# Tree-attention kernel: block-row loads and matmul transposes for K in the later groups, with a new key-unit order, PSUM unit layout and mask codes

A Trainium2 kernel in Tile, reviewed for correctness before it was run.

## The reference

~~~python
import numpy as np
def setup_inputs():
    batch, heads, seq, dim = 8, 12, 512, 64
    depth = int(np.log2(seq))
    return {
        "Q": np.random.randn(batch, heads, seq, dim).astype(np.float32),
        "K": np.random.randn(batch, heads, seq, dim).astype(np.float32),
        "V": np.random.randn(batch, heads, seq, dim).astype(np.float32),
    }
def reference(Q: np.ndarray, K: np.ndarray, V: np.ndarray) -> np.ndarray:
    batch, heads, seq, dim = Q.shape
    scale = 1.0 / np.sqrt(dim)
    mask = np.zeros((seq, seq))
    for i in range(seq):
        mask[i, i] = 1
        parent = i
        while parent > 0:
            parent = (parent - 1) // 2
            mask[i, parent] = 1
    scores = np.einsum('bhqd,bhkd->bhqk', Q, K) * scale
    scores = scores + (1 - mask) * (-1e9)
    weights = np.exp(scores - np.max(scores, axis=-1, keepdims=True))
    weights = weights / (np.sum(weights, axis=-1, keepdims=True) + 1e-10)
    return np.einsum('bhqk,bhkd->bhqd', weights, V).astype(np.float32)
import numpy as _np_drawn
_drawn = setup_inputs
def setup_inputs():
    _np_drawn.random.seed(105976188)
    return _drawn()
~~~

## The kernel before

This version passed the check below.

~~~python
from contextlib import ExitStack
import numpy as np
import ml_dtypes
import concourse.bass as bass
import concourse.tile as tile
from concourse import bass_utils, mybir
from concourse._compat import with_exitstack
CODE = 2048.0
CODE_ROWS = 40
NOUT = 10
BEHIND = 64
LANES = 8
COARSE = range(4, 12)
BESIDE = {"K": range(3, 12), "Q": range(3, 12)}
UNITS = (
    ("A", 0), ("B", 0), ("L", 3), ("L", 1), ("A", 3), ("B", 3),
    ("T", 0), ("T", 3), ("T", 2), ("T", 1),
    ("A", 2), ("B", 2), ("L", 0), ("L", 2), ("A", 1), ("B", 1),
)
ROWS = {"T": 0, "L": 32, "A": 64, "B": 96}
TOP = 6
TILE2 = (0, 12, 10, 2)
SELF = (2, 3, 2, 3)
ORDER = (2, 0, 3, 1)
PLACE = (1, 3, 0, 2)
def _psum_unit(u):
    return 9 * (u % 2) + u // 2
def _slot_layout(t):
    found = sorted((_psum_unit(u), ROWS[kind]) for u, (kind, s) in enumerate(UNITS) if s == t)
    return [r for _, r in found], [u for u, _ in found]
def _nodes(u0):
    return np.concatenate(
        [4 * (ROWS[kind] + np.arange(32)) + t for kind, t in UNITS[u0:u0 + 4]]
    )
def _path(n):
    return [1.0 if c == "1" else -1.0 for c in bin(n + 1)[3:]]
def _mask_codes():
    k1 = np.zeros((64, 128), np.float32)
    q1 = np.zeros((64, 4, 128), np.float32)
    k2 = np.zeros((64, 128), np.float32)
    q2 = np.zeros((64, 4, 128), np.float32)
    def key(codes, row, bits, col, node):
        path = _path(node)
        assert len(path) <= bits
        codes[row:row + len(path), col] = np.array(path) * CODE
        codes[row + bits, col] = -len(path) * CODE
    def query(codes, row, bits, col, node):
        path = _path(node)[:bits]
        codes[(slice(row, row + len(path)),) + col] = path
        codes[(row + bits,) + col] = 1.0
    for c, node in enumerate(_nodes(TOP)):
        key(k1, 0, 7, c, node)
    for t in range(4):
        for c, node in enumerate(_nodes(TILE2[t])):
            key(k2, 10 * t, 9, c, node)
        for p in range(128):
            node = 4 * p + t
            query(q1, 0, 7, (PLACE[t], p), node)
            if p >= 32:
                query(q2, 10 * (SELF[t] if p < 64 else t), 9, (PLACE[t], p), node)
    return np.concatenate([k1, q1.reshape(64, -1), k2, q2.reshape(64, -1)], axis=1)
EYE = ((0, 1, 2), (2, 3, 2), (6, -2, -1), (0, 3, 2), (1, 2, 1))
def _eye_twice():
    return np.concatenate([np.eye(128, dtype=np.float32)] * 2, axis=1)
@with_exitstack
def kernel_body(
    ctx: ExitStack,
    tc: tile.TileContext,
    Q: bass.AP,
    K: bass.AP,
    V: bass.AP,
    out: bass.AP,
):
    nc = tc.nc
    B, H, S, D = Q.shape
    P = nc.NUM_PARTITIONS
    assert S == 512 and D == 64 and P == 128 and (B * H) % 4 == 0
    scale = float(1.0 / np.sqrt(D))
    NH = B * H
    NQ = NH // 4
    NP = 2 * NQ
    KB, VB = 8, 16
    GP = KB // 2
    assert NH % VB == 0
    fp32 = mybir.dt.float32
    bf16 = mybir.dt.bfloat16
    AF = mybir.ActivationFunctionType
    ALU = mybir.AluOpType
    Qr = Q.rearrange("b h (p t) d -> p (b h) (t d)", t=4)
    Kr = K.rearrange("b h (p t) d -> p (b h) (t d)", t=4)
    Vr = V.rearrange("b h (p t) d -> p (b h) (t d)", t=4)
    Qc = Q.rearrange("b h (p s) d -> (b h p) (s d)", s=16)
    Or = out.rearrange("b h (p t) d -> p (b h) (t d)", t=4)
    perm_dram = nc.inline_tensor(_eye_twice().astype(ml_dtypes.bfloat16), name="tree_eye")
    code_dram = nc.inline_tensor(
        _mask_codes()[0:CODE_ROWS].astype(ml_dtypes.bfloat16), name="tree_codes"
    )
    ctx.enter_context(tc.manual_schedule())
    consts = ctx.enter_context(tc.tile_pool(name="consts", bufs=1))
    loads = ctx.enter_context(tc.tile_pool(name="loads", bufs=3))
    beside = ctx.enter_context(tc.tile_pool(name="beside", bufs=2))
    vloads = ctx.enter_context(tc.tile_pool(name="vloads", bufs=3))
    work = ctx.enter_context(tc.tile_pool(name="work", bufs=2))
    etpool = ctx.enter_context(tc.tile_pool(name="etpool", bufs=3))
    small = ctx.enter_context(tc.tile_pool(name="small", bufs=4))
    opool = ctx.enter_context(tc.tile_pool(name="opool", bufs=NOUT))
    olast = ctx.enter_context(tc.tile_pool(name="olast", bufs=GP))
    psS = ctx.enter_context(tc.tile_pool(name="psS", bufs=1, space=bass.MemoryType.PSUM))
    psT = ctx.enter_context(tc.tile_pool(name="psT", bufs=1, space=bass.MemoryType.PSUM))
    psO = ctx.enter_context(tc.tile_pool(name="psO", bufs=1, space=bass.MemoryType.PSUM))
    ptile = consts.tile([P, 256], bf16)
    codes = consts.tile([P, 1280], bf16)
    qcoarse = consts.tile([P, 2, 4, 4, 32], bf16)
    first = {}
    for name, src in (("K", Kr), ("Q", Qr)):
        first[name] = olast.tile([P, 2, 4, D], fp32, name="ol")
    def first_load(eng, name, src):
        eng.dma_start(
            out=first[name][:, :, :, :].rearrange("p h t d -> p h (t d)"), in_=src[:, 0:2, :]
        )
    first_load(nc.sync, "K", Kr)
    nc.scalar.dma_start(out=ptile[:, :], in_=perm_dram.ap())
    first_load(nc.scalar, "Q", Qr)
    nc.sync.dma_start(out=codes[0:CODE_ROWS, :], in_=code_dram.ap())
    eye = ptile[:, 0:256]
    def eye_blocks(first, x, y):
        return bass.AP(
            eye.tensor, eye.offset + 32 * first,
            [list(eye.ap[0]), [32 * x, 2], [32 * y, 2], [1, 32]],
        )
    qperm, *perms = [eye_blocks(*e) for e in EYE]
    k1code = codes[:, 0:128]
    q1code = codes[:, 128:640]
    k2code = codes[:, 640:768]
    q2code = codes[:, 768:1280]
    idle = consts.tile([P, 512], bf16)
    nc.vector.memset(idle[:, :], 0.0)
    warm = small.tile([P, 1], fp32, name="warm")
    nc.vector.memset(warm[:, :], 0.0)
    nc.scalar.activation(out=warm[:, :], in_=warm[:, :], func=AF.Exp, scale=scale)
    nc.scalar.copy(out=codes[64:64 + CODE_ROWS, :], in_=codes[0:CODE_ROWS, :])
    NV = 2
    NE = 3
    vts, e2s = [], []
    for n in range(NE):
        e2_n = consts.tile([P, 2, 4, 128], bf16, name=f"e2_{n}")
        nc.vector.memset(e2_n[:, :, :, 0:32], 0.0)
        e2s.append(e2_n)
    for n in range(NV):
        vt_n = consts.tile([P, VB, 5, D + 2], bf16, name=f"vt{n}")
        nc.vector.memset(vt_n[:, :, :, D:D + 1], 1.0)
        vts.append(vt_n)
    def head(i, a):
        g, x = divmod(i, GP)
        return KB * g + GP * a + x if g in COARSE else 2 * i + a
    def code_order(rows):
        for n, code in enumerate((q1code, q2code)):
            src = code[rows:rows + CODE_ROWS, :].rearrange("r (t p x) -> r x t p", t=4, x=4)
            nc.gpsimd.tensor_copy(out=qcoarse[rows:rows + CODE_ROWS, n, :, :, :], in_=src)
    qsts, ksts, vsts = {}, {}, {}
    issued = {(name, h) for name in ("kst", "qst") for h in (0, 1)}
    qTs, kTs, kqps, obs, ets, ofs = {}, {}, {}, {}, {}, {}
    def load(kept, pool, name, size, src, h0, n):
        b = h0 // size
        issued.update((name, h) for h in range(h0, h0 + n))
        if b not in kept:
            kept[b] = pool.tile([P, size, 4, D], bf16, name=name)
        return nc.gpsimd.dma_start(
            out=kept[b][:, h0 % size:h0 % size + n, :, :].rearrange("p h t d -> p h (t d)"),
            in_=src[:, h0:h0 + n, :],
        )
    def load_k(h0, n):
        return load(ksts, loads, "kst", KB, Kr, h0, n)
    def load_q(h0, n):
        if h0 // KB not in COARSE:
            return load(qsts, loads, "qst", KB, Qr, h0, n)
        assert n == KB
        g = h0 // KB
        issued.update(("qst", h) for h in range(h0, h0 + n))
        qsts[g] = loads.tile([P, 2, 16, D], bf16, name="qst")
        return nc.gpsimd.dma_start(
            out=qsts[g][:, :, :, :].rearrange("p g s d -> p g (s d)"),
            in_=Qc[32 * h0:32 * (h0 + n), :].rearrange("(g r) c -> r g c", g=2),
        )
    def load_v(h0, n):
        return load(vsts, vloads, "vst", VB, Vr, h0, n)
    def spread(copy, o, part, h0, h1):
        vt, vst = vts[o % NV][:, :, :, :], vsts[o][:, :, :, :]
        assert all(("vst", VB * o + h) in issued for h in range(h0, h1))
        vt, vst = vt.bitcast(mybir.dt.uint32), vst.bitcast(mybir.dt.uint32)
        w = D // 2
        if part < 4:
            first, slot, step = ((2, 0, 3), (2, 2, -1), (1, 3, -3), (1, 1, 1))[part]
            src = vst[32:64, h0:h1, slot, :]
            src = bass.AP(
                src.tensor, src.offset, [list(src.ap[0]), list(src.ap[1]), [step * w, 2], [1, w]]
            )
            dst = vt[32 * part:32 * part + 32, h0:h1, first:first + 3:2, 0:w]
        elif part < 6:
            r = part - 4
            src = vst[64:128, h0:h1, r:3 + r:2, :]
            dst = vt[64 * r:64 * r + 64, h0:h1, 1 + r:4 + r:2, 0:w]
        else:
            j = part - 6
            src = vst[0:32, h0:h1, UNITS[TOP + j][1], :]
            dst = vt[32 * j:32 * j + 32, h0:h1, 0, 0:w]
        return copy(out=dst, in_=src)
    def spread_top(o, h0=0, h1=VB):
        for part in range(6, 10):
            spread(nc.gpsimd.tensor_copy, o, part, h0, h1)
        for part in (4, 5) if o > 2 else ():
            spread(nc.gpsimd.tensor_copy, o, part, h0, h1)
    besides = {}
    def lay_beside(copy, name, g):
        kept = (ksts if name == "K" else qsts)[g]
        to = besides[name, g] = beside.tile([P, GP, 4, 2, D], bf16, name=f"{name}beside")
        dst = to[:, :, :, :, :].bitcast(mybir.dt.uint32)
        src = kept[:, :, :, :].bitcast(mybir.dt.uint32)
        if g not in COARSE:
            src = src.rearrange("p (x a) t w -> p x t a w", a=2)
        elif name == "Q":
            src = src.rearrange("p a s w -> p s a w")
        else:
            src = src.rearrange("p (a x) t w -> p (x t) a w", a=2)
        if g in COARSE:
            dst = dst.rearrange("p x t a w -> p (x t) a w")
        copy(out=dst, in_=src)
    def lay_q(g):
        lay_beside(nc.gpsimd.tensor_copy, "Q", g)
    halves_of, every = [slice(64 * a, 64 * a + 64) for a in range(2)], slice(0, P)
    def turned(name, g, t, both, single):
        if g in BESIDE[name]:
            return [(every, both(besides[name, g]).rearrange("p a d -> p (a d)"))]
        return [(halves_of[a], single(a)) for a in range(2)]
    def transpose_one(dst, rows, units, src, perm):
        step = units[1] - units[0]
        if units[2] - units[1] == step:
            dst = dst[rows, units[0]:units[3] + 1:step, :]
        else:
            gap = units[2] - units[0]
            dst = dst[rows, units[0]:units[0] + 2 * gap, :].rearrange(
                "p (x y) c -> p x y c", x=2
            )[:, :, 0:2, :]
        nc.tensor.transpose(out=dst, in_=src, identity=perm)
    def transpose_keys(i, kqp, half):
        g, x = divmod(i, GP)
        assert all(("kst", head(i, a)) in issued for a in range(2))
        for t in range(4):
            for rows, src in turned(
                "K", g, t, lambda b: b[:, x, t, :, :], lambda a: ksts[g][:, head(i, a) % KB, t, :]
            ):
                transpose_one(kqp[:, half, :, :], rows, _slot_layout(t)[1], src, perms[t])
    def transpose_coarse(i):
        g, x = divmod(i, GP)
        kqps[i] = psT.tile([P, 2, 32, 32], bf16, name="kqp")
        if x < 2:
            for half in range(2):
                transpose_keys(GP * g + 2 * x + half, kqps[i], half)
            return
        assert all(("qst", h) in issued for h in range(KB * g, KB * g + KB))
        for half in range(2):
            for y, t in enumerate(ORDER):
                four = 2 * x - 4 + half
                for rows, src in turned(
                    "Q", g, t, lambda b: b[:, four, t, :, :], lambda a: qsts[g][:, a, 4 * four + t, :]
                ):
                    dst = kqps[i][rows, half, y:y + 4 * 4:4, :]
                    nc.tensor.transpose(out=dst, in_=src, identity=eye[:, 0:128])
    def transpose(i, halves=(0, 1)):
        g = i // GP
        if g in COARSE:
            return transpose_coarse(i)
        if 0 in halves:
            kqps[i] = psT.tile([P, 2, 32, 32], bf16, name="kqp")
            transpose_keys(i, kqps[i], 0)
        assert all(("qst", h) in issued for h in (2 * i, 2 * i + 1))
        for y, t in enumerate(ORDER if 1 in halves else ()):
            for rows, src in turned(
                "Q", g, t, lambda b: b[:, i % GP, t, :, :], lambda a: qsts[g][:, 2 * i % KB + a, t, :]
            ):
                units = [2 * y, 2 * y + 1, 2 * y + 9, 2 * y + 10]
                transpose_one(kqps[i][:, 1, :, :], rows, units, src, qperm)
    kqgs = {}
    def evac(i):
        g, x = divmod(i, GP)
        if x == 0:
            kqgs[g] = work.tile([P, GP, 2, 16, 32], bf16, name="kq")
        dst = kqgs[g][:, x, :, :, :]
        if g in COARSE:
            dst = kqgs[g][:, 2 * (x % 2):2 * (x % 2) + 2, x // 2, :, :]
        if g in COARSE and x >= 2:
            src = kqps[i][:, :, 0:16, :].rearrange("p k u c -> p k (u c)")
            return nc.vector.tensor_copy(out=dst.rearrange("p k u c -> p k (u c)"), in_=src)
        src = kqps[i][:, :, 0:18, :]
        src = bass.AP(
            src.tensor, src.offset,
            [list(src.ap[0]), [1024, 2], [32, 8], [9 * 32, 2], [1, 32]],
        )
        nc.vector.tensor_copy(
            out=dst.rearrange("p k (x y) c -> p k x y c", y=2), in_=src
        )
    def keys(i, a, u):
        g, x = divmod(i, GP)
        return kqgs[g][64 * a:64 * a + 64, x, 0, u:u + 4, :].rearrange("p u c -> p (u c)")
    def columns(g, whole, lo, hi):
        whole = whole.rearrange("p (x c) -> p x c", x=4)
        if g in COARSE:
            return whole[:, :, lo // 4:hi // 4]
        return whole.rearrange("p x c -> p (x c)")[:, lo:hi]
    def queries(i, a, lo, hi):
        g, x = divmod(i, GP)
        rows = slice(64 * a, 64 * a + 64)
        if g in COARSE:
            return kqgs[g][rows, :, 1, 4 * x:4 * x + 4, :].rearrange("p x t c -> p x (t c)")[
                :, :, lo // 4:hi // 4
            ]
        return kqgs[g][rows, x, 1, :, :].rearrange("p u c -> p (u c)")[:, lo:hi]
    def query_codes(i, a, n, lo, hi):
        g = i // GP
        rows = slice(64 * a, 64 * a + CODE_ROWS)
        if g in COARSE:
            whole = qcoarse[rows, n, :, :, :].rearrange("p x t c -> p (x t c)")
        else:
            whole = (q1code, q2code)[n][rows, :]
        return columns(g, whole, lo, hi)
    def scores1(i):
        g = i // GP
        sp = psS.tile([P, 2, 512], fp32, name="s1")
        for a in range(2):
            nc.tensor.matmul(
                out=columns(g, sp[:, a, :], 0, 512), lhsT=k1code[64 * a:64 * a + CODE_ROWS, :],
                rhs=query_codes(i, a, 0, 0, 512), start=True, stop=False,
            )
        for a in range(2):
            nc.tensor.matmul(
                out=columns(g, sp[:, a, :], 0, 512), lhsT=keys(i, a, TOP),
                rhs=queries(i, a, 0, 512), start=False, stop=True,
            )
        et = etpool.tile([P, 2, 4, 128], bf16, name="e1")
        if g in COARSE:
            dst = et[:, :, :, :].rearrange("p a t (c x) -> p a (t c) x", x=4)
            src = sp[:, :, :].rearrange("p a (x c) -> p a c x", x=4)
        else:
            dst = et[:, :, :, :].rearrange("p a t c -> p (a t c)")
            src = sp[:, :, :].rearrange("p a c -> p (a c)")
        nc.scalar.activation(out=dst, in_=src, func=AF.Exp, scale=scale)
        ets[i] = et
    def scores2(i):
        g = i // GP
        sp = psS.tile([P, 2, 4, 128], fp32, name="s2")
        flat = sp[:, :, :, :].rearrange("p a t c -> p a (t c)")
        for a in range(2):
            nc.tensor.matmul(
                out=columns(g, flat[:, a, :], 32, 512), lhsT=k2code[64 * a:64 * a + CODE_ROWS, :],
                rhs=query_codes(i, a, 1, 32, 512), start=True, stop=False,
            )
        for t, lo, hi in ((2, 32, 192), (0, 192, 256), (3, 288, 448), (1, 448, 512)):
            for a in range(2):
                nc.tensor.matmul(
                    out=columns(g, flat[:, a, :], lo, hi), lhsT=keys(i, a, TILE2[t]),
                    rhs=queries(i, a, lo, hi), start=False, stop=t == 1,
                )
        dst, src = e2s[i % NE][:, :, :, 32:128], sp[:, :, :, 32:128]
        if g in COARSE:
            src = sp[:, :, :, :].rearrange("p a x (t c) -> p a t c x", t=4)[:, :, :, 8:32, :]
            pieces = [
                (dst[:, a, :, :].rearrange("p t (c x) -> p t c x", x=4), src[:, a, :, :, :])
                for a in range(2)
            ]
        else:
            pieces = [
                (dst.rearrange("p a t c -> p (a t) c"), src.rearrange("p a t c -> p (a t) c"))
            ]
        for dst, src in pieces:
            nc.scalar.activation(out=dst, in_=src, func=AF.Exp, scale=scale)
    def values(i):
        if i < NP - 1:
            obs[i] = ob = psO.tile([P, 2, 512], fp32, name="ob")
        else:
            obs[i] = ob = psS.tile([P, 2, 512], fp32, name="s1")
        e1, e2, vt = ets[i], e2s[i % NE], vts[(2 * i // VB) % NV]
        def product(e, a, t, tile_v, lo=0, hi=128, **flags):
            nc.tensor.matmul(
                out=ob[lo:hi, a, 65 * t:65 * t + 65],
                lhsT=e[:, a, PLACE[t], lo:hi],
                rhs=vt[:, head(i, a) % VB, tile_v, 0:D + 1],
                **flags,
            )
        def halves(a):
            for t in (0, 1):
                product(e2, a, t, 1 + SELF[t], 0, 64, start=False, stop=t == 1)
                product(e2, a, t, 1 + t, 64, 128, start=False, stop=t == 1)
        for a in range(2):
            for t in range(4):
                product(e1, a, t, 0, start=t == 0, stop=False)
            for t in (2, 3):
                product(e2, a, t, 1 + t, start=False, stop=False)
            if i == NP - 1:
                halves(a)
        if i < NP - 1:
            for a in range(2):
                halves(a)
    def norm(i):
        g = i // GP
        if i >= NP - GP:
            ofs[i] = olast.tile([P, 2, 4, D], fp32, name="ol")
        elif i % GP == 0:
            ofs[g] = opool.tile([P, KB, 4, D], fp32, name="of")
        o4 = obs[i][:, :, 0:260].rearrange("p a (t c) -> p a t c", c=D + 1)
        rec = small.tile([P, 2, 4, 1], fp32, name="rec")
        first, last = head(i, 0) % KB, head(i, 1) % KB
        for a, n in ((0, 2),) if i < NP - 1 else ((0, 1), (1, 1)):
            nc.vector.reciprocal(out=rec[:, a:a + n, :, :], in_=o4[:, a:a + n, :, D:D + 1])
            if i >= NP - GP:
                dst = ofs[i][:, a:a + n, :, :]
            elif n == 2:
                dst = ofs[g][:, first:last + 1:last - first, :, :]
            nc.vector.tensor_tensor(
                out=dst,
                in0=o4[:, a:a + n, :, 0:D],
                in1=rec[:, a:a + n, :, :].to_broadcast([P, n, 4, D]),
                op=ALU.mult,
            )
    def store(eng, q, h0=0, n=4):
        h = 4 * q + h0
        return eng.dma_start(
            out=Or[:, h:h + n, :],
            in_=ofs[h // KB][:, h % KB:h % KB + n, :, :].rearrange("p h t d -> p h (t d)"),
        )
    def store_pair(eng, i, a=0, n=2):
        h0, h1 = head(i, 0), head(i, 1)
        heads = slice(h0, h1 + 1, h1 - h0) if n == 2 else slice(head(i, a), head(i, a) + 1)
        return eng.dma_start(
            out=Or[:, heads, :],
            in_=ofs[i][:, a:a + n, :, :].rearrange("p h t d -> p h (t d)"),
        )
    def pool_program():
        Q_BEFORE = {
            3: (code_order, 0), 4: (load_k, 6 * KB, KB), 5: (spread_top, 3, 0, KB), 6: (spread_top, 3, KB, VB),
            9: (spread_top, 4, KB, VB), 10: (spread_top, 5, KB, VB),
        }
        ops = [
            (load_k, 2, 2), (load_q, 2, 2), (load_v, 0, 8), (load_k, 4, 4),
            (load_q, 4, 2), (load_q, 6, 2), (load_k, 8, 4), (load_k, 12, 2),
            (load_q, 8, 4), (load_v, 8, 8), (load_k, 14, 2), (load_q, 12, 4),
            (load_q, 16, 8), (load_v, 16, 2), (load_k, 16, 4), (load_v, 18, 2),
            (load_v, 20, 4), (load_k, 20, 4), (load_v, 24, 8), (load_q, 24, 8),
            (load_k, 24, 8), (load_k, 32, 4), (load_k, 36, 4), (spread_top, 1, 0, KB),
            (load_v, 32, 8), (load_q, 32, 8), (code_order, 0), (load_k, 40, 8),
            (code_order, 64), (spread_top, 1, KB, VB),
        ]
        stored = 0
        for h in range(40, NH, KB):
            if h == 40:
                ops += [(load_v, h, KB), (load_q, h, KB)]
            else:
                ops += [(load_k, h, KB), (load_q, h, KB)]
            if h + KB < NH:
                ops.append((load_v, h + KB, KB))
            if h % VB == KB:
                ops.append((spread_top, h // VB, 0, KB))
            elif h >= 48:
                ops.append((spread_top, h // VB - 1, KB, VB))
            while 4 * stored + 4 + BEHIND <= h + KB:
                ops.append((store, nc.gpsimd, stored))
                stored += 1
        ops.append((spread_top, NH // VB - 1, KB, VB))
        ops += [(store, nc.gpsimd, q) for q in range(stored, NQ - 2)]
        ops += [(store_pair, nc.gpsimd, i) for i in (NP - 4, NP - 3)]
        for g in BESIDE["Q"]:
            if g in Q_BEFORE:
                ops.insert(ops.index(Q_BEFORE[g]), (lay_q, g))
                continue
            moved = [n for n, op in enumerate(ops) if op[0] in (load_k, load_q, load_v, store, store_pair)]
            at = moved.index(ops.index((load_q, KB * g, KB))) + LANES
            ops.insert(moved[at] + 1, (lay_q, g))
        return ops
    def ready(op, i):
        f, args = op[0], op[1:]
        if f in (load_k, load_q):
            g = args[0] // KB - 3
            name = "K" if f is load_k else "Q"
            return (name, g) in besides if g in BESIDE[name] else done >= GP * (g + 1)
        if f is code_order:
            return True
        if f is lay_q:
            return done >= GP * (args[0] - 1)
        if f is load_v:
            return 2 * i >= args[0] + args[1] - 3 * VB
        if f is spread_top:
            return 2 * i >= VB * (args[0] + 1 - NV)
        if f is store_pair:
            return i > args[1]
        return i >= GP * (args[1] // 2 + 1)
    BY_VECTOR = {
        0: [(0, 0, 0, 8), (0, 7, 0, 8), (0, 2, 0, 8), (0, 6, 0, 8), (0, 9, 0, 4), (0, 3, 0, 8), (0, 8, 4, 8)],
        1: [(0, 4, 4, 8)],
        2: [(0, 1, 4, 8), (0, 4, 8, 16)],
        3: [(0, 5, 8, 16)],
        4: [(0, 7, 8, 16), (0, 3, 8, 16), (0, 0, 8, 16)],
        6: [(1, 1, 0, 8)],
        7: [(1, 5, 0, 8)],
        8: [(1, 0, 0, 8), (1, 3, 0, 8)],
        9: [(1, 1, 8, 16)],
        10: [(1, 3, 8, 16)],
        11: [(1, 0, 8, 16)],
        13: [(2, 2, 0, 8)],
        14: [(2, 3, 0, 8)],
        15: [(2, 0, 0, 8)],
        16: [(2, 4, 0, 8)],
        17: [(2, 2, 8, 16)],
        18: [(2, 3, 8, 16)],
        19: [(2, 0, 8, 16)],
    }
    BY_SCALAR = {
        0: [(0, 8, 0, 4), (0, 1, 0, 4), (0, 4, 0, 4), (0, 5, 0, 8)],
        2: [(0, 9, 4, 8)],
        3: [(0, 1, 8, 12), (0, 9, 8, 16)],
        4: [(0, 8, 8, 16), (0, 2, 8, 16), (0, 6, 8, 12)],
        5: [(0, 6, 12, 16)],
        6: [(0, 1, 12, 16)],
        7: [(1, 4, 0, 8), (1, 2, 0, 8)],
        10: [(1, 2, 8, 16)],
        11: [(1, 4, 8, 16)],
        12: [(1, 5, 8, 16)],
        13: [(2, 1, 0, 8)],
        14: [(2, 5, 0, 8)],
        17: [(2, 1, 8, 16)],
        18: [(2, 5, 8, 16)],
        19: [(2, 4, 8, 16)],
    }
    STEADY_VECTOR = {0: 0, 1: 1, 2: 2, 3: 3}
    STEADY_SCALAR = {}
    def spread_by(copy, table, steady, i):
        todo = list(table.get(i, []))
        for lead, h0 in ((4, 0), (0, 8)):
            o, j = divmod(i + lead, 8)
            if o >= 3 and o < NH // VB and j in steady:
                todo.append((o, steady[j], h0, h0 + 8))
        for args in todo:
            spread(copy, *args)
    program = pool_program()
    def pool(i):
        while program and ready(program[0], i):
            op = program.pop(0)
            op[0](*op[1:])
    def spin(name, n):
        pool, shape = (psS, [P, 2, 512]) if name == "s1" else (psO, [P, 2, 512])
        tile = pool.tile(shape, fp32, name=name)
        for _ in range(n):
            nc.tensor.matmul(
                out=tile[:, 0, :], lhsT=idle[:, 0:128], rhs=idle[:, :], start=True, stop=True
            )
    def lay_k(i):
        for g in BESIDE["K"]:
            if i == K_TURN.get(g, GP * g - 5):
                lay_beside(nc.vector.tensor_copy, "K", g)
    spin("s1", 9)
    for kept, name, src in ((ksts, "kst", "K"), (qsts, "qst", "Q")):
        kept[0] = loads.tile([P, KB, 4, D], bf16, name=name)
        nc.vector.tensor_copy(out=kept[0][:, 0:2, :, :], in_=first[src][:, :, :, :])
    TWICE = (12, 13, 14)
    K_TURN = {3: 10, 4: 12}
    FIRST = ['XKSQ', 'SXXXKXQDVAT', 'SVAKQ', 'STV', 'SKQV', 'STVD', 'SVT', 'SVKQ', 'SVDKQ']
    done = 1
    pool(-1)
    transpose(0)
    evac(0)
    valued = False
    for i in range(NP + 1):
        steps = FIRST[i] if i < len(FIRST) else "STVT" if i in TWICE else "STV" if i > 12 else "SVT"
        steps = "SV" if i == 10 else steps
        for n, step in enumerate(steps):
            if step == "S" and i < NP:
                scores1(i)
                scores2(i)
            if step == "V" and i >= 1:
                values(i - 1)
                norm(i - 1)
                valued = True
            if step == "T" and done < NP:
                transpose(done)
                evac(done)
                done += 1
                if "T" not in steps[n + 1:]:
                    lay_k(i)
            if step == "K":
                transpose(done, (0,))
            if step == "Q":
                transpose(done, (1,))
                evac(done)
                done += 1
            if step == "X":
                spin("s1" if valued else "ob", 2)
            if step == "D":
                spread_by(nc.vector.tensor_copy, BY_VECTOR, STEADY_VECTOR, i)
            if step == "A":
                spread_by(nc.scalar.copy, BY_SCALAR, STEADY_SCALAR, i)
        if "D" not in steps:
            spread_by(nc.vector.tensor_copy, BY_VECTOR, STEADY_VECTOR, i)
        if "A" not in steps:
            spread_by(nc.scalar.copy, BY_SCALAR, STEADY_SCALAR, i)
        if "T" not in steps:
            lay_k(i)
        pool(i)
        if i == NP - 1:
            store_pair(nc.sync, NP - 2)
    assert not program
    store_pair(nc.sync, NP - 1, 0, 1)
    store_pair(nc.scalar, NP - 1, 1, 1)
_INS = ['Q', 'K', 'V']
_OUTS = [((8, 12, 512, 64), 'float32')]
def kernel(**inputs):
    import numpy as _np
    import concourse.bacc as _bacc
    import concourse.tile as _tile
    from concourse import mybir as _mybir
    from concourse.bass_utils import run_bass_kernel_spmd as _run
    nc = _bacc.Bacc("TRN2", target_bir_lowering=False, num_devices=1)
    arrays, args = {}, []
    for name in _INS:
        a = _np.ascontiguousarray(inputs[name])
        if a.dtype.kind in "iu":
            a = a.astype(_np.int64)
        arrays[f"in_{name}_dram"] = a
        args.append(nc.dram_tensor(f"in_{name}_dram", a.shape, _mybir.dt.from_np(a.dtype), kind="ExternalInput").ap())
    for i, (shape, dtype) in enumerate(_OUTS):
        dt = _mybir.dt.from_np(_np.dtype(dtype))
        args.append(nc.dram_tensor(f"out_{i}_dram", shape, dt, kind="ExternalOutput").ap())
    with _tile.TileContext(nc) as tc:
        kernel_body(tc, *args)
    r = _run(nc, [arrays], core_ids=[0])
    got = tuple(r.results[0][f"out_{i}_dram"] for i in range(len(_OUTS)))
    return got[0]
~~~

## The change

For head groups 4 to 11 the change loads K in the same 16-nodes-per-row layout that Q already uses. It transposes K with identity matmuls into an fp32 view of the PSUM tile, so that one evacuation by VectorE and one by ScalarE lay down the keys of all four pairs of a group. The 16 key units get a second order for these groups, and the mask codes, the V spreading and the second-tile offsets follow it. Top-row queries now carry a masking code in the second score product, so a coarse group needs only one Exp there instead of two.

~~~diff
--- before.py
+++ after.py
@@ -10,33 +10,46 @@
 NOUT = 10
 BEHIND = 64
 LANES = 8
 COARSE = range(4, 12)
+COARSE_K = range(4, 12)
 BESIDE = {"K": range(3, 12), "Q": range(3, 12)}
-UNITS = (
-    ("A", 0), ("B", 0), ("L", 3), ("L", 1), ("A", 3), ("B", 3),
-    ("T", 0), ("T", 3), ("T", 2), ("T", 1),
-    ("A", 2), ("B", 2), ("L", 0), ("L", 2), ("A", 1), ("B", 1),
-)
+FOUR = (("A", 0), ("B", 0), ("L", 1), ("L", 3), ("A", 3), ("B", 3))
+OTHER = (("A", 2), ("B", 2), ("L", 2), ("L", 0), ("A", 1), ("B", 1))
+TOPS = {False: (3, 0, 1, 2), True: (3, 1, 2, 0)}
+UNITS = {
+    False: FOUR + tuple(("T", t) for t in TOPS[False]) + OTHER,
+    True: OTHER + tuple(("T", t) for t in TOPS[True]) + FOUR,
+}
 ROWS = {"T": 0, "L": 32, "A": 64, "B": 96}
 TOP = 6
-TILE2 = (0, 12, 10, 2)
+TILE2 = {False: (0, 12, 10, 2), True: (10, 2, 0, 12)}
 SELF = (2, 3, 2, 3)
 ORDER = (2, 0, 3, 1)
 PLACE = (1, 3, 0, 2)
 def _psum_unit(u):
-    return 9 * (u % 2) + u // 2
+    return 9 * (u % 2) + 7 - u // 2
 def _slot_layout(t):
-    found = sorted((_psum_unit(u), ROWS[kind]) for u, (kind, s) in enumerate(UNITS) if s == t)
+    found = sorted(
+        (_psum_unit(u), ROWS[kind]) for u, (kind, s) in enumerate(UNITS[False]) if s == t
+    )
     return [r for _, r in found], [u for u, _ in found]
-def _nodes(u0):
+def _blocks(rows):
+    for first in range(8):
+        for x in range(-3, 4):
+            for y in range(-3, 4):
+                found = [first, first + y, first + x, first + x + y]
+                if min(found) >= 0 and max(found) < 8 and [32 * (b % 4) for b in found] == rows:
+                    return first, x, y
+    raise AssertionError(rows)
+def _nodes(u0, coarse=False):
     return np.concatenate(
-        [4 * (ROWS[kind] + np.arange(32)) + t for kind, t in UNITS[u0:u0 + 4]]
+        [4 * (ROWS[kind] + np.arange(32)) + t for kind, t in UNITS[coarse][u0:u0 + 4]]
     )
 def _path(n):
     return [1.0 if c == "1" else -1.0 for c in bin(n + 1)[3:]]
 def _mask_codes():
-    k1 = np.zeros((64, 128), np.float32)
+    k1 = np.zeros((64, 256), np.float32)
     q1 = np.zeros((64, 4, 128), np.float32)
     k2 = np.zeros((64, 128), np.float32)
     q2 = np.zeros((64, 4, 128), np.float32)
     def key(codes, row, bits, col, node):
@@ -47,20 +60,24 @@
     def query(codes, row, bits, col, node):
         path = _path(node)[:bits]
         codes[(slice(row, row + len(path)),) + col] = path
         codes[(row + bits,) + col] = 1.0
-    for c, node in enumerate(_nodes(TOP)):
-        key(k1, 0, 7, c, node)
+    for n in range(2):
+        for c, node in enumerate(_nodes(TOP, n == 1)):
+            key(k1, 0, 7, 128 * n + c, node)
     for t in range(4):
-        for c, node in enumerate(_nodes(TILE2[t])):
+        assert (_nodes(TILE2[False][t]) == _nodes(TILE2[True][t], True)).all()
+        for c, node in enumerate(_nodes(TILE2[False][t])):
             key(k2, 10 * t, 9, c, node)
         for p in range(128):
             node = 4 * p + t
             query(q1, 0, 7, (PLACE[t], p), node)
             if p >= 32:
                 query(q2, 10 * (SELF[t] if p < 64 else t), 9, (PLACE[t], p), node)
+            else:
+                q2[10 * t + 9, PLACE[t], p] = 1.0
     return np.concatenate([k1, q1.reshape(64, -1), k2, q2.reshape(64, -1)], axis=1)
-EYE = ((0, 1, 2), (2, 3, 2), (6, -2, -1), (0, 3, 2), (1, 2, 1))
+EYE = ((2, 1, -2),) + tuple(_blocks(_slot_layout(t)[0]) for t in range(4))
 def _eye_twice():
     return np.concatenate([np.eye(128, dtype=np.float32)] * 2, axis=1)
 @with_exitstack
 def kernel_body(
@@ -89,8 +106,9 @@
     Qr = Q.rearrange("b h (p t) d -> p (b h) (t d)", t=4)
     Kr = K.rearrange("b h (p t) d -> p (b h) (t d)", t=4)
     Vr = V.rearrange("b h (p t) d -> p (b h) (t d)", t=4)
     Qc = Q.rearrange("b h (p s) d -> (b h p) (s d)", s=16)
+    Kc = K.rearrange("b h (p s) d -> (b h p) (s d)", s=16)
     Or = out.rearrange("b h (p t) d -> p (b h) (t d)", t=4)
     perm_dram = nc.inline_tensor(_eye_twice().astype(ml_dtypes.bfloat16), name="tree_eye")
     code_dram = nc.inline_tensor(
         _mask_codes()[0:CODE_ROWS].astype(ml_dtypes.bfloat16), name="tree_codes"
@@ -108,9 +126,9 @@
     psS = ctx.enter_context(tc.tile_pool(name="psS", bufs=1, space=bass.MemoryType.PSUM))
     psT = ctx.enter_context(tc.tile_pool(name="psT", bufs=1, space=bass.MemoryType.PSUM))
     psO = ctx.enter_context(tc.tile_pool(name="psO", bufs=1, space=bass.MemoryType.PSUM))
     ptile = consts.tile([P, 256], bf16)
-    codes = consts.tile([P, 1280], bf16)
+    codes = consts.tile([P, 1408], bf16)
     qcoarse = consts.tile([P, 2, 4, 4, 32], bf16)
     first = {}
     for name, src in (("K", Kr), ("Q", Qr)):
         first[name] = olast.tile([P, 2, 4, D], fp32, name="ol")
@@ -128,12 +146,12 @@
             eye.tensor, eye.offset + 32 * first,
             [list(eye.ap[0]), [32 * x, 2], [32 * y, 2], [1, 32]],
         )
     qperm, *perms = [eye_blocks(*e) for e in EYE]
-    k1code = codes[:, 0:128]
-    q1code = codes[:, 128:640]
-    k2code = codes[:, 640:768]
-    q2code = codes[:, 768:1280]
+    k1codes = {False: codes[:, 0:128], True: codes[:, 128:256]}
+    q1code = codes[:, 256:768]
+    k2code = codes[:, 768:896]
+    q2code = codes[:, 896:1408]
     idle = consts.tile([P, 512], bf16)
     nc.vector.memset(idle[:, :], 0.0)
     warm = small.tile([P, 1], fp32, name="warm")
     nc.vector.memset(warm[:, :], 0.0)
@@ -168,30 +186,33 @@
         return nc.gpsimd.dma_start(
             out=kept[b][:, h0 % size:h0 % size + n, :, :].rearrange("p h t d -> p h (t d)"),
             in_=src[:, h0:h0 + n, :],
         )
+    def load_coarse(kept, name, src, h0, n):
+        assert n == KB
+        issued.update((name, h) for h in range(h0, h0 + n))
+        to = kept[h0 // KB] = loads.tile([P, 2, 16, D], bf16, name=name)
+        return nc.gpsimd.dma_start(
+            out=to[:, :, :, :].rearrange("p g s d -> p g (s d)"),
+            in_=src[32 * h0:32 * (h0 + n), :].rearrange("(g r) c -> r g c", g=2),
+        )
     def load_k(h0, n):
+        if h0 // KB in COARSE_K:
+            return load_coarse(ksts, "kst", Kc, h0, n)
         return load(ksts, loads, "kst", KB, Kr, h0, n)
     def load_q(h0, n):
-        if h0 // KB not in COARSE:
-            return load(qsts, loads, "qst", KB, Qr, h0, n)
-        assert n == KB
-        g = h0 // KB
-        issued.update(("qst", h) for h in range(h0, h0 + n))
-        qsts[g] = loads.tile([P, 2, 16, D], bf16, name="qst")
-        return nc.gpsimd.dma_start(
-            out=qsts[g][:, :, :, :].rearrange("p g s d -> p g (s d)"),
-            in_=Qc[32 * h0:32 * (h0 + n), :].rearrange("(g r) c -> r g c", g=2),
-        )
+        if h0 // KB in COARSE:
+            return load_coarse(qsts, "qst", Qc, h0, n)
+        return load(qsts, loads, "qst", KB, Qr, h0, n)
     def load_v(h0, n):
         return load(vsts, vloads, "vst", VB, Vr, h0, n)
     def spread(copy, o, part, h0, h1):
         vt, vst = vts[o % NV][:, :, :, :], vsts[o][:, :, :, :]
         assert all(("vst", VB * o + h) in issued for h in range(h0, h1))
         vt, vst = vt.bitcast(mybir.dt.uint32), vst.bitcast(mybir.dt.uint32)
         w = D // 2
         if part < 4:
-            first, slot, step = ((2, 0, 3), (2, 2, -1), (1, 3, -3), (1, 1, 1))[part]
+            first, slot, step = ((2, 2, -1), (2, 0, 3), (1, 1, 1), (1, 3, -3))[part]
             src = vst[32:64, h0:h1, slot, :]
             src = bass.AP(
                 src.tensor, src.offset, [list(src.ap[0]), list(src.ap[1]), [step * w, 2], [1, w]]
             )
@@ -201,9 +222,9 @@
             src = vst[64:128, h0:h1, r:3 + r:2, :]
             dst = vt[64 * r:64 * r + 64, h0:h1, 1 + r:4 + r:2, 0:w]
         else:
             j = part - 6
-            src = vst[0:32, h0:h1, UNITS[TOP + j][1], :]
+            src = vst[0:32, h0:h1, TOPS[o * VB // KB in COARSE_K][j], :]
             dst = vt[32 * j:32 * j + 32, h0:h1, 0, 0:w]
         return copy(out=dst, in_=src)
     def spread_top(o, h0=0, h1=VB):
         for part in range(6, 10):
@@ -217,9 +238,9 @@
         dst = to[:, :, :, :, :].bitcast(mybir.dt.uint32)
         src = kept[:, :, :, :].bitcast(mybir.dt.uint32)
         if g not in COARSE:
             src = src.rearrange("p (x a) t w -> p x t a w", a=2)
-        elif name == "Q":
+        elif name == "Q" or g in COARSE_K:
             src = src.rearrange("p a s w -> p s a w")
         else:
             src = src.rearrange("p (a x) t w -> p (x t) a w", a=2)
         if g in COARSE:
@@ -232,16 +253,13 @@
         if g in BESIDE[name]:
             return [(every, both(besides[name, g]).rearrange("p a d -> p (a d)"))]
         return [(halves_of[a], single(a)) for a in range(2)]
     def transpose_one(dst, rows, units, src, perm):
-        step = units[1] - units[0]
-        if units[2] - units[1] == step:
-            dst = dst[rows, units[0]:units[3] + 1:step, :]
-        else:
-            gap = units[2] - units[0]
-            dst = dst[rows, units[0]:units[0] + 2 * gap, :].rearrange(
-                "p (x y) c -> p x y c", x=2
-            )[:, :, 0:2, :]
+        dst = dst[rows, units[0], :]
+        x, y = units[2] - units[0], units[1] - units[0]
+        dst = bass.AP(
+            dst.tensor, dst.offset, [list(dst.ap[0]), [32 * x, 2], [32 * y, 2], [1, 32]]
+        )
         nc.tensor.transpose(out=dst, in_=src, identity=perm)
     def transpose_keys(i, kqp, half):
         g, x = divmod(i, GP)
         assert all(("kst", head(i, a)) in issued for a in range(2))
@@ -249,11 +267,41 @@
             for rows, src in turned(
                 "K", g, t, lambda b: b[:, x, t, :, :], lambda a: ksts[g][:, head(i, a) % KB, t, :]
             ):
                 transpose_one(kqp[:, half, :, :], rows, _slot_layout(t)[1], src, perms[t])
+    def rows_of(kqp):
+        return kqp[:, :, :, :].rearrange("p k u c -> p (k u c)").bitcast(fp32)
+    def transpose_rows(i, first):
+        b = besides["K", i // GP]
+        flat = rows_of(kqps[i])
+        def put(j, t, unit, kind, dims):
+            n, size, to, of = dims
+            nc.tensor.matmul(
+                out=bass.AP(
+                    flat.tensor, flat.offset + 256 * j + 8 * unit,
+                    [list(flat.ap[0]), [64, 4], [8 * to, n], [1, 8 * size]],
+                ),
+                lhsT=b[:, j, t, :, :].rearrange("p a d -> p (a d)"),
+                rhs=bass.AP(
+                    eye.tensor, eye.offset + 8 * kind,
+                    [list(eye.ap[0]), [32, 4], [8 * of, n], [1, 8 * size]],
+                ),
+                start=True, stop=True,
+            )
+        for j in range(4):
+            if first:
+                put(j, 3, 2, 0, (2, 3, 3, 1))
+                put(j, 1, 0, 2, (2, 2, 3, -2))
+            else:
+                put(j, 2, 0, 2, (3, 2, 2, -1))
+                put(j, 0, 6, 2, (1, 2, 1, 1))
+                put(j, 0, 3, 1, (2, 1, 2, -1))
     def transpose_coarse(i):
         g, x = divmod(i, GP)
         kqps[i] = psT.tile([P, 2, 32, 32], bf16, name="kqp")
+        if x < 2 and g in COARSE_K:
+            assert all(("kst", h) in issued for h in range(KB * g, KB * g + KB))
+            return transpose_rows(i, x == 0)
         if x < 2:
             for half in range(2):
                 transpose_keys(GP * g + 2 * x + half, kqps[i], half)
             return
@@ -277,11 +325,13 @@
         for y, t in enumerate(ORDER if 1 in halves else ()):
             for rows, src in turned(
                 "Q", g, t, lambda b: b[:, i % GP, t, :, :], lambda a: qsts[g][:, 2 * i % KB + a, t, :]
             ):
-                units = [2 * y, 2 * y + 1, 2 * y + 9, 2 * y + 10]
+                units = sorted(_psum_unit(4 * y + n) for n in range(4))
                 transpose_one(kqps[i][:, 1, :, :], rows, units, src, qperm)
     kqgs = {}
+    def copy_k(x, **what):
+        return nc.scalar.copy(**what) if x else nc.vector.tensor_copy(**what)
     def evac(i):
         g, x = divmod(i, GP)
         if x == 0:
             kqgs[g] = work.tile([P, GP, 2, 16, 32], bf16, name="kq")
@@ -290,12 +340,23 @@
             dst = kqgs[g][:, 2 * (x % 2):2 * (x % 2) + 2, x // 2, :, :]
         if g in COARSE and x >= 2:
             src = kqps[i][:, :, 0:16, :].rearrange("p k u c -> p k (u c)")
             return nc.vector.tensor_copy(out=dst.rearrange("p k u c -> p k (u c)"), in_=src)
-        src = kqps[i][:, :, 0:18, :]
+        if g in COARSE_K:
+            src, to = rows_of(kqps[i]), kqgs[g][:, 0, 0, 4 - 4 * x, :]
+            src = bass.AP(
+                src.tensor, src.offset,
+                [list(src.ap[0]), [64, 4], [32, 2], [1, 32], [256, 4]],
+            )
+            to = bass.AP(
+                to.tensor, to.offset,
+                [list(to.ap[0]), [1024, 4], [256, 2], [4, 32], [1, 4]],
+            )
+            return copy_k(x, out=to, in_=src)
+        src = kqps[i][:, :, _psum_unit(0), :]
         src = bass.AP(
             src.tensor, src.offset,
-            [list(src.ap[0]), [1024, 2], [32, 8], [9 * 32, 2], [1, 32]],
+            [list(src.ap[0]), [1024, 2], [-32, 8], [9 * 32, 2], [1, 32]],
         )
         nc.vector.tensor_copy(
             out=dst.rearrange("p k (x y) c -> p k x y c", y=2), in_=src
         )
@@ -327,9 +388,9 @@
         g = i // GP
         sp = psS.tile([P, 2, 512], fp32, name="s1")
         for a in range(2):
             nc.tensor.matmul(
-                out=columns(g, sp[:, a, :], 0, 512), lhsT=k1code[64 * a:64 * a + CODE_ROWS, :],
+                out=columns(g, sp[:, a, :], 0, 512), lhsT=k1codes[g in COARSE_K][64 * a:64 * a + CODE_ROWS, :],
                 rhs=query_codes(i, a, 0, 0, 512), start=True, stop=False,
             )
         for a in range(2):
             nc.tensor.matmul(
@@ -348,32 +409,27 @@
     def scores2(i):
         g = i // GP
         sp = psS.tile([P, 2, 4, 128], fp32, name="s2")
         flat = sp[:, :, :, :].rearrange("p a t c -> p a (t c)")
+        low = 0 if g in COARSE else 32
         for a in range(2):
             nc.tensor.matmul(
-                out=columns(g, flat[:, a, :], 32, 512), lhsT=k2code[64 * a:64 * a + CODE_ROWS, :],
-                rhs=query_codes(i, a, 1, 32, 512), start=True, stop=False,
+                out=columns(g, flat[:, a, :], low, 512), lhsT=k2code[64 * a:64 * a + CODE_ROWS, :],
+                rhs=query_codes(i, a, 1, low, 512), start=True, stop=False,
             )
         for t, lo, hi in ((2, 32, 192), (0, 192, 256), (3, 288, 448), (1, 448, 512)):
             for a in range(2):
                 nc.tensor.matmul(
-                    out=columns(g, flat[:, a, :], lo, hi), lhsT=keys(i, a, TILE2[t]),
+                    out=columns(g, flat[:, a, :], lo, hi), lhsT=keys(i, a, TILE2[g in COARSE_K][t]),
                     rhs=queries(i, a, lo, hi), start=False, stop=t == 1,
                 )
-        dst, src = e2s[i % NE][:, :, :, 32:128], sp[:, :, :, 32:128]
-        if g in COARSE:
-            src = sp[:, :, :, :].rearrange("p a x (t c) -> p a t c x", t=4)[:, :, :, 8:32, :]
-            pieces = [
-                (dst[:, a, :, :].rearrange("p t (c x) -> p t c x", x=4), src[:, a, :, :, :])
-                for a in range(2)
-            ]
+        if g in COARSE:
+            dst = e2s[i % NE][:, :, :, :].rearrange("p a t (c x) -> p a (t c) x", x=4)
+            src = sp[:, :, :, :].rearrange("p a x c -> p a c x")
         else:
-            pieces = [
-                (dst.rearrange("p a t c -> p (a t) c"), src.rearrange("p a t c -> p (a t) c"))
-            ]
-        for dst, src in pieces:
-            nc.scalar.activation(out=dst, in_=src, func=AF.Exp, scale=scale)
+            dst = e2s[i % NE][:, :, :, 32:128].rearrange("p a t c -> p (a t) c")
+            src = sp[:, :, :, 32:128].rearrange("p a t c -> p (a t) c")
+        nc.scalar.activation(out=dst, in_=src, func=AF.Exp, scale=scale)
     def values(i):
         if i < NP - 1:
             obs[i] = ob = psO.tile([P, 2, 512], fp32, name="ob")
         else:
@@ -444,9 +500,9 @@
             (load_q, 4, 2), (load_q, 6, 2), (load_k, 8, 4), (load_k, 12, 2),
             (load_q, 8, 4), (load_v, 8, 8), (load_k, 14, 2), (load_q, 12, 4),
             (load_q, 16, 8), (load_v, 16, 2), (load_k, 16, 4), (load_v, 18, 2),
             (load_v, 20, 4), (load_k, 20, 4), (load_v, 24, 8), (load_q, 24, 8),
-            (load_k, 24, 8), (load_k, 32, 4), (load_k, 36, 4), (spread_top, 1, 0, KB),
+            (load_k, 24, 8), (load_k, 32, 8), (spread_top, 1, 0, KB),
             (load_v, 32, 8), (load_q, 32, 8), (code_order, 0), (load_k, 40, 8),
             (code_order, 64), (spread_top, 1, KB, VB),
         ]
         stored = 0
~~~

## The check

The check is the build for the chip, then a run in the instruction-level simulator with its race detector on. The run must end, and the outputs must be finite and agree with the reference within bounds. The ways it can end:

A. it passes
B. a data race: two accesses to the same memory (SBUF, PSUM or DRAM) that nothing orders, a PSUM bank conflict among them
C. a semaphore race: a wait that different increments can meet, or an increment or clear that is not ordered with a wait and can change what the wait sees
D. deadlock or hang: instructions wait on each other for ever, whether the build finds the cycle, the simulator stops, or the run times out
E. NaN or inf turns up in an output or on the way
F. wrong values: finite, but they differ from the reference by more than the check allows
G. a read of memory that was never written or still holds another tile's data, or an access out of bounds
H. the build refuses the kernel: no space, an operand or instruction that the hardware rules do not allow, or a check of the builder such as low-precision accumulation
I. the chip stops the program with an error

## The review, before the run

**Key order.** `UNITS[True]` is A2 B2 L2 L0 A1 B1 T3 T1 T2 T0 A0 B0 L1 L3 A3 B3. `TILE2[True]` = (10, 2, 0, 12) selects the same four node lists as `TILE2[False]`, and the new assert proves it. One `k2` therefore serves both orders, while `k1` has two versions. Code columns are 256+512+128+512 = 1408, which matches the slices.

**transpose_rows, x = 0.** The t=3 put writes units 2..7 as T3 L3 A3 L3 A3 B3. The t=1 put then writes units 0,1 = A1 B1 and overwrites 3,4 with T1 L1. The result A1 B1 T3 T1 | L1 L3 A3 B3 equals target units 4..7 and 12..15.

**transpose_rows, x = 1.** The puts leave A2 B2 L2 L0 | T2 T0 A0 B0, which equals units 0..3 and 8..11. `4 - 4 * x` and the `[256, 2]` step place both cases.
- The overwrites use `start=True`, in PE program order. `spin` already rewrites one region this way.
- Clearing written-bits elsewhere in the bank is harmless, because nothing accumulates there and the data stays.
- Each put stays inside 256 fp32, so inside one bank. All 1024 fp32 are written before evacuation.
- Eye columns stay within 0..127, including the negative steps.

**Evacuation.** The source offset is 256j + 64·head + 8·unit + p'. The destination is 1024·head + 32·unit + 4p' + j, which is node row 4p'+j. Only the key half of `kq` is touched. Identity products are exact in fp32, so the bf16 copy is exact.

**Fine groups.** The new `_psum_unit` gives slot units (7,10,13,16), (0,3,6,9), (1,2,11,12) and (4,5,14,15). All have the form u, u+y, u+x, u+x+y. `_blocks` finds a solution for each row list. Query rows [2,0,3,1] match `(2, 1, -2)`. The `[-32, 8]` evacuation starts at unit 7 and ends at unit 0, so it is in bounds.

**V.** Parts 0..3 give L2/L1, L0/L3, L1/L2 and L3/L0, matching the swapped L order in all four tiles. `TOPS[o * VB // KB in COARSE_K]` is consistent, since a V block holds groups 2o and 2o+1 and the switch falls at o = 2.

**Second scores.** Coarse columns 0..31 and 256..287 receive codes only. A top-row query scores at most −7·2048 plus a small QK term, so Exp sees about −1790 and gives 0. The e2 top columns stay zero. The code matmul with `start=True` now covers all 512 columns that Exp reads, so nothing unwritten is read.

**Ordering.** kqp has one slot. The x=2 transposes wait for ScalarE's read through the tile release. The ScalarE copy depends only on earlier PE work, so program order gives no cycle. `lay_k(4)` is emitted at i=12 and the first coarse transpose at i=13. Merging two K loads into `(load_k, 32, 8)` keeps the same readiness condition, and the `lay_q` placements shift uniformly.

**Space.** PSUM uses 8 banks, as before. SBUF comes to about 212,096 bytes per partition against about 208 KiB. The wider codes cost 256 of the previous ~1,150 spare bytes, which is tight but fits.

**Least trusted.** `nc.scalar.copy(**what)` gets patterns with four free dimensions. Every earlier ScalarE instruction had at most three, and the old `pieces` loop split a truly four-dimensional Exp by head. VectorE already took four, as in the old evac. Here the source `[64,4],[32,2],[1,32],[256,4]` folds to two dimensions. The destination folds to three, because `[4,32],[1,4]` is contiguous. If lowering folds each operand on its own, the instruction fits three dimensions. If the limit is checked on the patterns as written, the build refuses it. No line settles this, but the fold makes acceptance more likely.

Chances: A 0.70, B 0.04, C 0.01, D 0.03, E 0.01, F 0.06, G 0.02, H 0.12, I 0.01.

Forecast: A

## The result

The version passed the check. It also gave the right result on a Trainium2 chip.

## Why

No run with a part left out is shown, so the reasons below come from the code. The pass and the right result on the chip fix only the outcome.

**Overlapping identity products.** `put(j, 3, 2, 0, (2, 3, 3, 1))` fills PSUM units 2 to 7 with T3 L3 A3 L3 A3 B3. `put(j, 1, 0, 2, (2, 2, 3, -2))` then writes A1 B1 into units 0 and 1 and T1 L1 into units 3 and 4. What remains is A1 B1 T3 T1 and L1 L3 A3 B3, which are units 4..7 and 12..15 of `UNITS[True]`.

Both writers are on the tensor engine. The Trainium skill's page "PSUM — Partial Sum Buffer" says matmul writes land in issue order. `start=True` makes the second product overwrite. With `start=False` there, T1 would be added to L3. With the two lines swapped, L3 and A3 would stand where T1 and L1 belong. Neither slip was run.

Each `j` takes 256 fp32 words, so two share a bank. A later `start=True` clears the written-bits of its neighbour but not its data, and nothing accumulates there afterwards.

**Interleaving at evacuation.** A coarse row holds 16 nodes, so slot row 4p'+j lies at `256*j` plus p'. The source `[1, 32], [256, 4]` against the destination `[4, 32], [1, 4]` puts it in place. `4 - 4 * x` and `[256, 2]` choose units 4 and 12 for x = 0, and units 0 and 8 for x = 1. Using `4 * x` would swap the halves and pair keys with the wrong mask codes (not run). Each product has one nonzero term, so the fp32 value converts back to bf16 unchanged.

**A second evacuating engine.** `copy_k` uses VectorE for x = 0 and ScalarE for x = 1. Counting `done` through `FIRST` and trips 9 to 12, it is 15 after trip 12. Transpose 16 is therefore the second of trip 13, 17 and 18 belong to trip 14, and 19 to trip 15. `lay_k` lays group 4 beside at trip 12, before all of these.

`psT` has one slot, so transpose 18 must wait for the ScalarE copy of 17. That copy waits for work placed before it, so no cycle arises. The key and query halves of `kq` are disjoint.

**Whole-tile Exp.** `low = 0` makes the code product write every column that the single Exp now reads. The new line `q2[10 * t + 9, PLACE[t], p] = 1.0` gives a top-row query at most −7·2048, or −1792 after the scale of 0.125, plus a small score. Exp underflows to zero, so the columns cleared once by `memset` stay zero. Without that line, the columns holding only a code product would yield exp(0) = 1 and add false weight. With `low` left at 32, Exp would read words this product never wrote. Neither was run.

**Key, code and V order.** The assert inside `_mask_codes` forces both `TILE2` orders to name the same nodes, so one `k2` serves both. The top tile differs between the orders, hence two `k1` codes and `TOPS[o * VB // KB in COARSE_K]`. A V block spans groups 2o and 2o+1, and `COARSE_K` starts at 4, so no block straddles the change. Starting it at 5 would break block 2.

**Loads.** `load_coarse` asserts `n == KB`. The old pair `(load_k, 32, 4), (load_k, 36, 4)` would have tripped it, so the merge into `(load_k, 32, 8)` is required.

**Unsettled.** The build accepted `nc.scalar.copy` with four free dimensions. Whether it folded them or allows four as written is not shown. The SBUF margin is a hand count. No timing is given.

## On a chip

This version also gave the right result on a chip, so for these inputs little is left open. The Trainium skill's PSUM page says that two engines touching one PSUM bank and quadrant together raise an error and can spoil data; the check counts such a conflict as a race and reported none, and here the single `psT` slot and the waits Tile derives keep the tensor engine and the ScalarE copy apart. That rests on the skill page and the code.

## The review in hindsight

The forecast was right. Two steps carried it: replaying the `put` calls unit by unit, overwrites included, against `UNITS[True]`, and checking that the code product "now covers all 512 columns that Exp reads". The V parts, the fine-group unit layout and the trip order of `lay_k` were also closed with numbers.

The largest doubt was the ScalarE copy with four free dimensions, and the review said "No line settles this". The fold it computed is correct: two dimensions for the source and three for the destination. It did not weigh that the skill's SBUF page describes an operand as step and count pairs in a 4-D tensor layout, with the partitions taken separately. That could have lowered the 0.12 given to a refused build, though it does not say which layout this instruction uses.

One step was thin: "the `lay_q` placements shift uniformly" was stated without the count. Groups 7, 8 and 11 are placed by counting from `(load_q, KB * g, KB)`, which the removed entry precedes, and the other six are placed before a named operation other than the removed one, so their order holds.

## What to carry to other kernels

When partial products overwrite one another in PSUM, replay the writes in issue order, confirm that each overwriting matmul clears the written-bits and that no group still accumulating shares its bank and quadrants, and compare the final layout with the reader's index table. When a read is widened to a whole tile, check that every added column is written and that its value is harmless downstream. When a layout changes for only some groups, check every table that depends on it at the group where the switch falls, including loads split into smaller pieces.
